# A change to a kernel

A Trainium2 kernel in raw Bass for eight cores. Each change is traced through the code before it is run; then its result is given, and at the end why.

## The inputs

From the reference program:

~~~python
D_MODEL = 1024
BATCH = 8
SEQ = 2048
DEPTH = 4
N_META = 16
EXPAND = 2
D_INNER = EXPAND * D_MODEL
POOL_WINDOWS = (2, 4, 8, 16)
N_POOL_GROUPS = len(POOL_WINDOWS)
POOL_GROUP = D_INNER // N_POOL_GROUPS
GLA_HEADS = 4
GLA_DK_TOTAL = D_INNER // 2
GLA_DK = GLA_DK_TOTAL // GLA_HEADS
GLA_DV = D_INNER // GLA_HEADS
GATE_RANK = 16
GATE_TAU = 16.0
CHUNK = 64
EPS = 1e-6
N_POOL_LAYERS = (DEPTH + 1) // 2
N_GLA_LAYERS = DEPTH // 2
GLA_IN = 2 * GLA_DK_TOTAL + 2 * D_INNER + GATE_RANK
kernel_name = "hybrid_pool_gla_meta_trunk"
def setup_inputs(seed: int = 0) -> dict:
    key = jax.random.key(seed)
    ks = jax.random.split(key, 16)
    f32 = jnp.float32
    nrm = lambda k, shape, s: jax.random.normal(k, shape, f32) * s
    return {
        "x": nrm(ks[0], (BATCH, SEQ, D_MODEL), 1.0),
        "meta": nrm(ks[1], (N_META, D_MODEL), 1.0),
        "final_norm": 1.0 + nrm(ks[2], (D_MODEL,), 0.02),
        "pool_norm": 1.0 + nrm(ks[3], (N_POOL_LAYERS, D_MODEL), 0.02),
        "pool_w_in": nrm(ks[4], (N_POOL_LAYERS, D_MODEL, 2 * D_INNER), D_MODEL ** -0.5),
        "pool_w_grp": nrm(ks[5], (N_POOL_LAYERS, N_POOL_GROUPS, POOL_GROUP, POOL_GROUP), POOL_GROUP ** -0.5),
        "pool_scale": 1.0 + nrm(ks[6], (N_POOL_LAYERS, D_INNER), 0.02),
        "pool_w_out": nrm(ks[7], (N_POOL_LAYERS, D_INNER, D_MODEL), D_INNER ** -0.5),
        "gla_norm": 1.0 + nrm(ks[8], (N_GLA_LAYERS, D_MODEL), 0.02),
        "gla_w_in": nrm(ks[9], (N_GLA_LAYERS, D_MODEL, GLA_IN), D_MODEL ** -0.5),
        "gla_w_gate2": nrm(ks[10], (N_GLA_LAYERS, GATE_RANK, GLA_DK_TOTAL), GATE_RANK ** -0.5),
        "gla_b_gate": nrm(ks[11], (N_GLA_LAYERS, GLA_DK_TOTAL), 0.1),
        "gla_head_norm": 1.0 + nrm(ks[12], (N_GLA_LAYERS, D_INNER), 0.02),
        "gla_w_out": nrm(ks[13], (N_GLA_LAYERS, D_INNER, D_MODEL), D_INNER ** -0.5),
    }
~~~

## The kernel

This version passes the check below. Parts that the changes do not touch are left out, as marked.

~~~python
from contextlib import ExitStack
import heapq
import numpy as np
import concourse.bass as bass
import concourse.mybir as mybir
from concourse.bass_utils import run_bass_kernel_spmd
F32 = mybir.dt.float32
BF16 = mybir.dt.bfloat16
AF = mybir.ActivationFunctionType
ALU = mybir.AluOpType
D = 1024
SEQ = 2048
NMETA = 16
L = SEQ + NMETA
# ... lines 15 to 19 left out
class Buf:
    __slots__ = ("name", "lw", "rd", "psum", "lo", "hi", "phase", "over")
    def __init__(self, name, psum=False, lo=None, hi=None, phase=None):
        self.name = name
        self.lw = None
        self.rd = []
        self.psum = psum
        self.lo, self.hi, self.phase = lo, hi, phase
        self.over = []
class Op:
    __slots__ = ("i", "eng", "fn", "deps", "dur", "tail", "sem", "bytes", "idx", "semval", "done", "prio", "users", "nd", "vc", "start", "lat", "port", "boost")
class Prog:
# ... lines 32 to 40 left out
        deps = {}
# ... lines 42 to 68 left out
        op.deps = deps
# ... lines 70 to 72 left out
        op.eng, op.fn, op.dur, op.tail = eng, fn, dur, tail
# ... lines 74 to 78 left out
    def op(self, eng, fn, reads, writes, dur, tail=150.0, port=False):
        o = self._new(eng, fn, reads, writes, dur, tail)
        o.port = port
        return o
    def dma(self, queue, sem, fn, reads, writes, nbytes, lat=0.0):
        op = self._new(queue, fn, reads, writes, 570.0 if queue == "pool" else 60.0, 0.0)
        op.lat = lat
        op.sem, op.bytes = sem, nbytes
        self.dsems.setdefault(sem, 0)
        return op
    def schedule(self):
# ... lines 90 to 103 left out
        def release(o):
            t = 0.0
            for d in o.deps:
                do = ops[d]
                lat = self.SEM + (self.PE_SLACK if o.eng == "pe" else 0.0)
                if do.eng == o.eng and do.sem is None:
# ... lines 110 to 117 left out
        while left:
# ... lines 119 to 149 left out
            if o.sem is None:
# ... lines 151 to 179 left out
    def place(self):
# ... lines 181 to 183 left out
        for e in ENGS:
            for o in self.order[e]:
                if o.sem is None:
                    cnt[e] += 1
                    o.idx = cnt[e]
        for o in self.seq:
            if o.sem is not None:
# ... lines 191 to 195 left out
        for o in self.seq:
            k = known[o.eng]
            waits = {}
            for d, raw in sorted(o.deps.items(), reverse=True):
                do = ops[d]
                if do.sem is None:
# ... lines 202 to 216 left out
            for key, val in waits.items():
                for d in o.deps:
                    do = ops[d]
                    dk = do.eng if do.sem is None else do.sem
# ... lines 221 to 226 left out
            if o.sem is None:
# ... lines 228 to 231 left out
            self.q[o.eng].append((waits, o))
    def emit(self, nc, E):
# ... lines 234 to 236 left out
        def replay(e, h):
            for waits, o in self.q[e]:
# ... lines 239 to 243 left out
                if o.sem is not None:
# ... lines 245 to 251 left out
        def _(h):
            replay("act", h)
        @block.vector
        def _(h):
            replay("dve", h)
        @block.gpsimd
        def _(h):
            replay("pool", h)
        @block.sync
# ... lines 261 to 269 stand in the diff
            inv[g, t] = float(w) / min(t + 1, w)
    c[:, 256:320] = inv.reshape(1, 64)
    return c
BLOCKS = [([0, 1], 0, 144)] + [([2 * k, 2 * k + 1], 144 + 256 * (k - 1), 256) for k in range(1, 8)] + [([16], 1936, 128)]
NB = len(BLOCKS)
# ... lines 275 to 282 stand in the diff
    return 0 if i == 0 else NMETA + (i - 1) * 128
# ... lines 284 to 288 left out
def build(n_layers=4):
    nc = bass.Bass("TRN2", target_bir_lowering=False, dynamic_dma_scratch_size=4096)
# ... lines 291 to 311 stand in the diff
    ones = sb("ones", [128, 128], BF16)
    invw = sb("invw", [128, 64], F32)
    vec = sb("vec", [128, 80], F32)
    nbias = sb("nbias", [128, 16], F32)
    gT = sb("gT", [128, 40], F32)
    epsc = sb("epsc", [128, 1], F32)
# ... lines 318 to 336 stand in the diff
        ("ke0", 6144, BF16, [128, 2, 256]), ("ke1", 7168, BF16, [128, 2, 256]),
# ... lines 338 to 344 left out
        ("sg1", 24192, F32, [128, 2, 256]), ("gs1", 24192, F32, [128, 2, 256]),
# ... lines 346 to 352 stand in the diff
        ("gs2", 32384, F32, [128, 2, 256]), ("gs3", 34432, F32, [128, 2, 256]),
        ("sq0", 36736, BF16, [128, 512]), ("y0", 37760, BF16, [128, 512]), ("y1", 38784, BF16, [128, 512]),
# ... lines 355 to 362 stand in the diff
    for name, lo, dtype, shape in plan:
        size = (2 if dtype == BF16 else 4) * int(np.prod(shape[1:]))
        T[name] = nc.alloc_sbuf_tensor_at(name, shape, dtype, offset=base + lo)
        b = Buf(name, lo=lo, hi=lo + size)
# ... lines 367 to 370 left out
        A[name] = b
    yTT = [nc.alloc_sbuf_tensor_at("yTT%d" % i, [128, 2, 4, 128], BF16, offset=base + 26240 + 2048 * i) for i in range(3)]
    def mm(reads, writes, lst, side=1):
        dur = 0.0
        for o_, l_, r_, st, sp_ in lst:
            dur += max(28.0, (free_n(r_) / 2.4 + 2.5) / side)
        def fn(e):
            ins = None
            for o_, l_, r_, st, sp_ in lst:
                ins = e.matmul(o_, lhsT=l_, rhs=r_, start=st, stop=sp_)
            return ins
        P.op("pe", fn, reads, writes, dur, 170.0)
    def act(reads, writes, out_, in_, func, scale=1.0, bias=0.0, psum=False):
        dur = free_n(in_) / 1.2 + (165.0 if psum else 200.0)
        for v in (scale, bias):
            if not isinstance(v, float):
                dur += 93.0
        kw = {}
        if not (isinstance(bias, float) and bias == 0.0):
            kw["bias"] = bias
        return P.op("act", lambda e: e.activation(out=out_, in_=in_, func=func, scale=scale, **kw), reads, writes, dur, 60.0)
    def dve_dur(n):
        return n / 0.96 + 150.0
    def stt(reads, writes, out_, a, s, b, op0, op1):
        P.op("dve", lambda e: e.scalar_tensor_tensor(out=out_, in0=a, scalar=s, in1=b, op0=op0, op1=op1),
             reads, writes, dve_dur(free_n(out_)) + (0.0 if isinstance(s, float) else 55.0), 40.0, not any(b_.psum for b_ in reads))
    def tt(eng, reads, writes, out_, a, b, op):
        n = free_n(out_)
        P.op(eng, lambda e: e.tensor_tensor(out=out_, in0=a, in1=b, op=op), reads, writes,
             dve_dur(n) if eng == "dve" else n * 1.95 + 180.0, 60.0, not any(b_.psum for b_ in reads))
    def copy(eng, reads, writes, out_, a):
        n = free_n(out_)
        P.op(eng, lambda e: e.tensor_copy(out=out_, in_=a), reads, writes,
             dve_dur(n) if eng == "dve" else n * 1.0 + 190.0, 60.0, eng == "pool")
    def dma(queue, sem, out_, in_, reads, writes, nbytes):
        P.dma(queue, sem, lambda q: q.dma_start(out=out_, in_=in_), reads, writes, nbytes)
    b_tri, b_iw, b_seg, b_kem, b_mtri = Buf("tri"), Buf("iw"), Buf("seg"), Buf("kem"), Buf("mtri")
    b_ones, b_eps, b_nb = Buf("ones"), Buf("eps"), Buf("nb")
# ... lines 409 to 412 left out
    P.op("pool", lambda e: e.memset(seg[:, :].rearrange("p (s m) -> p s m", s=4)[:, :, 0:1], 0.0), [], [b_seg], 200.0)
    def warm(k):
        mm([b_ones], [bank[0]], [(PS[0][:, 0:128], ones[:], ones[:], True, True) for _ in range(k)])
    pscale = lambda j, c: vec[:, 16 * j + c:16 * j + c + 1]
# ... lines 417 to 423 stand in the diff
        if after is not None:
            op.deps[after.i] = True
# ... lines 426 to 437 left out
        for _ in range(min(k, len(pend))):
            pend.pop(0)[1]()
    def load_unit(ui):
        if ui >= len(units):
            return
        li, u = units[ui]
        s = ui % 2
        W = Wt[s]
        if li % 2 == 0:
            if ui == 0:
# ... lines 448 to 453 stand in the diff
                          "Wi%d%d" % (p, q), Wb[s][p][2 * q:2 * q + 2])
# ... lines 455 to 476 left out
    def defer(k, fn):
        later.append([k, fn])
# ... lines 479 to 490 left out
    def proj_bank():
        b = projs[0][rot[0] % len(projs[0])]
        rot[0] += 1
        return b
    orot = [0]
    outs = [(4, 5, 6)]
    def out_bank():
        b = outs[0][orot[0] % len(outs[0])]
        orot[0] += 1
        return b
    statb = [7]
    def fold(ui, part):
        s = ui % 2
        W = Wt[s]
# ... lines 505 to 507 left out
        for mt in (2 * part, 2 * part + 1):
# ... lines 509 to 519 left out
    def fold_later(ui):
# ... lines 521 to 586 stand in the diff
        mm([hnTb[t_] for t_ in tiles] + [b_wglr], [bank[b]],
# ... lines 588 to 619 stand in the diff
            po = PS[b][:, 0:2 * w].rearrange("p (f m) -> p f m", f=2)
# ... lines 621 to 628 stand in the diff
        outs[0] = (4, 5, 6)
        statb[0] = 7
        for gi in range(4):
            ui = ui0 + gi
# ... lines 633 to 635 left out
            W = Wt[s]
            Wc = W[0][:, :].rearrange("p (kc n) -> p kc n", kc=8)
            Wz = W[1][:, :].rearrange("p (k kc n) -> p k kc n", k=2, kc=8)
            Wo = W[2][:, :].rearrange("p (oc n) -> p oc n", oc=4)
            def pool_block(bi, gi=gi, ui=ui, s=s, Wo=Wo, w=w, u=u, Wc=Wc, Wz=Wz):
# ... lines 641 to 659 left out
                def uproj(ks=(0, 1)):
# ... lines 661 to 667 left out
                    for k in ks:
                        b = proj_bank()
                        pu = PS[b][:, 0:2 * n].rearrange("p (f m) -> p f m", f=2)
                        mm(rd + Wb[s][0], [bank[b]],
                           [(pu[:, f, :], Wc[:, kc, (2 * k + f) * 128:(2 * k + f + 1) * 128], hnT[:, kc, c0:c0 + n], kc == 0, kc == 7)
                            for f in range(2) for kc in range(8)])
                        for f in range(2):
                            act([bank[b], b_vec], [A[Un]], U[:, 2 * k + f, 16:16 + n], pu[:, f, :], AF.Copy,
# ... lines 676 to 682 stand in the diff
                            load_unit(ui + 2)
                    e_ = 16 + n
                    steps = {2: [], 4: [("SA", "U", 14, 1), ("SB", "SA", 16, 2)],
# ... lines 686 to 692 left out
                    if w == 2:
                        fin = "SA" if bi % 2 else "SB"
                        tt("pool", [A[Un]], [A[fin]], T[fin][:, :, 16:e_], U[:, :, 15:e_ - 1], U[:, :, 16:e_], ALU.subtract)
                        if bi == 0:
                            P.op("pool", lambda e, fin=fin: e.memset(T[fin][:, :, 16:17], 0.0), [], [A[fin]], 200.0)
                        F = T[fin]
                        stt([A[fin], A[Yn]], [A[Yn]], Y[:, :, 0:n], F[:, :, 16:e_], 0.5, Y[:, :, 0:n], ALU.mult, ALU.mult)
                        defer(LAG[w], finish)
                        return
                    F = T[fin]
                    if bi == 0:
                        iw = invw[:, u * 16:u * 16 + 16].unsqueeze(1).to_broadcast([128, 4, 16])
                        tt("dve", [A[fin], b_iw], [A[fin]], F[:, :, 16:32], F[:, :, 16:32], iw, ALU.mult)
                    stt([A[fin], A[Un]], [A[fin]], F[:, :, 16:e_], F[:, :, 16:e_], 1.0 / w, U[:, :, 16:e_], ALU.mult, ALU.subtract)
                    tt("dve", [A[fin], A[Yn]], [A[Yn]], Y[:, :, 0:n], F[:, :, 16:e_], Y[:, :, 0:n], ALU.mult)
# ... lines 708 to 718 stand in the diff
            parts = [pool_block(bi) for bi in range(NB)]
            for bi, (zproj, uproj, chain) in enumerate(parts):
                if li == 0 and gi == 0:
# ... lines 722 to 751 stand in the diff
                pump(3 if bi > 1 or ui > 0 else 0)
# ... lines 753 to 758 stand in the diff
    def gla_layer(li, ui0):
        j = li // 2
        last = li == n_layers - 1
        steps = [(hd, bi) for hd in range(4) for bi in range(NB)]
        NS = len(steps)
# ... lines 764 to 766 left out
        def offs_of(bi):
# ... lines 768 to 774 stand in the diff
            return s, [W[0][:, 0:2048].rearrange("p (kc n) -> p kc n", kc=8), W[0][:, 2048:4096].rearrange("p (kc n) -> p kc n", kc=8),
                       W[1][:, :].rearrange("p (kc n) -> p kc n", kc=8), W[2][:, :].rearrange("p (kc n) -> p kc n", kc=8),
                       W[3][:, :].rearrange("p (oc n) -> p oc n", oc=4)]
        def gates(k_):
            if k_ >= NS:
                return
            hd, bi = steps[k_]
            tiles, c0, n = BLOCKS[bi]
# ... lines 783 to 839 left out
        def v(k_):
# ... lines 841 to 844 left out
            for t_, o, m in offs_of(bi):
# ... lines 846 to 854 left out
                act([bank[b]], [A[vn]], T[vn][:, :], PS[b][:, :], AF.Copy, psum=True)
        def z(k_):
            hd, bi = steps[k_]
            s, (Wq, Wk, Wv, Wz, Wo) = weights(hd)
# ... lines 859 to 865 stand in the diff
                    gn = "gs%d" % (2 * ((bi + 1) % 2) + k)
                    gs, gsb = T[gn][:, :, :].rearrange("p a b -> p (a b)"), A[gn]
                    act([bank[b]], [gsb], gs, PS[b][:, :], AF.Exp, scale=-1.0, psum=True)
                    act([gsb], [gsb], gs, gs, AF.Ln, bias=1.0)
# ... lines 870 to 872 left out
            sz, b_sz = T["sz%d" % (k_ % 3)], A["sz%d" % (k_ % 3)]
# ... lines 874 to 884 left out
        def att(k_):
            hd, bi = steps[k_]
            tiles, c0, n = BLOCKS[bi]
            par = k_ % 2
            qe, ke, am, b_am = T["qe%d" % par], T["ke%d" % par], T["am%d" % par], A["am%d" % par]
            todo = [x for x in offs_of(bi) if not (last and x[0] == 0)]
            lhs = lambda t_, o, dc: kem[:, dc, :, :].rearrange("p a b -> p (a b)") if t_ == 0 else ke[:, dc, o:o + 128]
# ... lines 892 to 898 stand in the diff
                    tt("dve", [bank[3], b_mk], [b_am], am[:, o:o + m], PS[3][:, o:o + m], mk[:, 0:m], ALU.mult)
        def core(k_, k):
            hd, bi = steps[k_]
            t_, o, m = offs_of(bi)[k]
            par = k_ % 2
            qe, am = T["qe%d" % par], T["am%d" % par]
            b_qe, b_am = A["qe%d" % par], A["am%d" % par]
            sz, b_sz = T["sz%d" % (k_ % 3)], A["sz%d" % (k_ % 3)]
# ... lines 907 to 909 left out
            if tok(bi):
# ... lines 911 to 914 left out
                st, b_st = T["st%d" % k], A["st%d" % k]
                P.op("act", lambda e: e.activation(out=T["sq0"][:], in_=PS[5][:, :], func=AF.Square, accum_out=st[:, 0:1]),
                     [bank[5]], [A["sq0"], b_st], 620.0, 60.0)
                act([b_st, b_eps], [b_st], st[:, 0:1], st[:, 0:1], AF.Ln, scale=1.0 / 512, bias=epsc[:, 0:1])
                act([b_st], [b_st], st[:, 0:1], st[:, 0:1], AF.Exp, scale=-0.5)
                gn = "gs%d" % (2 * ((bi + 1) % 2) + k)
# ... lines 921 to 926 stand in the diff
                po = PS[5][:, 0:4 * m].rearrange("p (f m) -> p f m", f=4)
                lst = []
                sn = ["Sb%d%d" % ((t_ + 1) % 2, dc) for dc in range(2)]
                for ec in range(4):
                    lst.append((po[:, ec, :], vb[:, ec * 128:(ec + 1) * 128], am[:, o:o + m], True, t_ == 0))
                    if t_ > 0:
                        for dc in range(2):
                            lst.append((po[:, ec, :], T[sn[dc]][:, ec * 128:(ec + 1) * 128], qe[:, dc, o:o + m], False, dc == 1))
# ... lines 935 to 947 stand in the diff
            if t_ == NT - 1:
# ... lines 949 to 966 left out
        def scale(k_):
            hd, bi = steps[k_]
            if tok(bi):
                return
            tiles, c0, n = BLOCKS[bi]
# ... lines 972 to 985 stand in the diff
        slot()
# ... lines 987 to 992 left out
        for k_, (hd, bi) in enumerate(steps):
# ... lines 994 to 996 left out
            if bi == 0:
                s = ui % 2
                for q in range(4):
                    wo = Wt[s][3][:, 1024 * q:1024 * q + 1024]
                    P.op("dve", lambda e, wo=wo, q=q, hd=hd: e.tensor_scalar(out=wo, in0=wo, scalar1=hnorm(j, hd * 4 + q), scalar2=None, op0=ALU.mult),
# ... lines 1002 to 1009 stand in the diff
            slot()
# ... lines 1011 to 1019 left out
            defer(1, lambda k_=k_: scale(k_))
            def finish(k_=k_, hd=hd, bi=bi, ui=ui):
                s, (Wq, Wk, Wv, Wz, Wo) = weights(hd)
# ... lines 1023 to 1039 stand in the diff
                fold_later(ui + 1)
            if bi == NB - 1:
                assert not pend
    P.op("act", lambda e: e.activation(out=epsc[:], in_=epsc[:], func=AF.Copy), [b_eps], [b_eps], 100.0)
# ... lines 1044 to 1055 stand in the diff
    for _ in range(40):
        slot()
    P.schedule()
# ... lines 1059 to 1062 left out
    for o in P.ops:
        if o.sem is not None and o.sem.startswith("out"):
# ... lines 1065 to 1073 left out
def prep_inputs(x, meta, final_norm, pool_norm, pool_w_in, pool_w_grp, pool_scale, pool_w_out,
# ... lines 1075 to 1080 left out
    for li in range(4):
        j = li // 2
        for gi in range(4):
            W = wp[4 * li + gi]
# ... lines 1085 to 1103 left out
    wglrp = np.zeros((2, 128, 8, 32), np.float32)
    wg2p = np.zeros((2, 128, 1024), np.float32)
    for j in range(2):
        vecp[:, 16 * j:16 * j + 16] = pool_scale[j].reshape(16, 128).T
        vecp[:, 32 + 16 * j:48 + 16 * j] = gla_head_norm[j].reshape(16, 128).T
        vecp[:, 64 + 8 * j:72 + 8 * j] = gla_b_gate[j].reshape(8, 128).T
        wglrp[j, :, :, 0:16] = gla_w_in[j][:, 6144:6160].reshape(8, 128, 16).transpose(1, 0, 2)
        for q in range(4):
# ... lines 1112 to 1131 stand in the diff
                             gla_norm, gla_w_in, gla_w_gate2, gla_b_gate, gla_head_norm, gla_w_out)
    if _n_layers not in _NC_CACHE:
# ... lines 1134 to 1138 left out
~~~

## The check

Each version is built for the chip and then run in the instruction-level simulator with its race detector on. The run must end, and the outputs must be finite and agree with the reference within bounds. A version can fail by a data race, a semaphore race, a deadlock, NaN or inf, wrong values, a read of memory that it has not written, or a refusal by the build. The simulator fills memory that was never written with NaN and refuses most reads of bytes that still belong to an earlier tile. The race detector takes semaphore waits and drains, with what follows from them, as order. Queue order serves between TensorE's matmuls and transposes, except in the row-tile case below; on another engine it does not order a compute instruction's write after an earlier compute instruction's read, whatever the distance. It also counts as data races, when nothing orders them, two engines on one PSUM bank and 32-partition quadrant, reads included; two matmuls from different row tiles of one tiling mode into one bank and quadrant; and two Pool instructions in which different Q7 cores both read or both write the same 16 partitions, the cores being counted from each operand's start partition. A wait on an engine's compute instruction covers its earlier compute instructions. Most reads of SBUF or PSUM bytes last written under another tensor's name are refused, padding included.

## Change 1, to the kernel above

~~~diff
--- before.py
+++ after.py
@@ -261,9 +261,10 @@
         def _(h):
             replay("sp", h)
 def host_consts():
-    c = np.zeros((128, 512), np.float32)
+    c = np.zeros((128, 384), np.float32)
     c[:, 320:336] = np.tile(np.concatenate([np.triu(np.ones((16, 16), np.float32)), np.zeros((16, 16), np.float32)]), (4, 1))
-    c[:, 0:128] = c[:, 128:256] = np.triu(np.ones((128, 128), np.float32))
+    c[:, 0:128] = np.triu(np.ones((128, 128), np.float32))
+    c[:, 128:256] = np.eye(128, dtype=np.float32)
     inv = np.ones((4, 16), np.float32)
     for g, w in enumerate(WINS):
         for t in range(16):
@@ -275,8 +276,7 @@
 BOOST = 8000.0
 LAZY = 4
 LZ = (1,)
-FT = NB - 2
-FB = NB - 2
+PEN = (1, 2, 3)
 GROUPS = (1, 3, 2, 0)
 LAG = {2: 2, 4: 2, 8: 4, 16: 4}
 def tile_col0(i):
@@ -291,21 +291,23 @@
     dt = lambda name, shape: nc.dram_tensor(name, shape, F32, kind="ExternalInput").ap()
     x = dt("x", [128, 8 * L])
     gainT = dt("gainT", [128, 40])
+    gainR = dt("gainR", [5, 1024])
     wpack = dt("wpack", [16, 128, 16384])
     vecp = dt("vecp", [128, 80])
     wglrp = dt("wglrp", [2, 128, 8 * 32])
     wg2p = dt("wg2p", [2, 128, 1024])
-    cst = dt("cst", [128, 512])
+    cst = dt("cst", [128, 384])
     out = nc.dram_tensor("out", [128, 8 * SEQ], F32, kind="ExternalOutput").ap()
     P = Prog()
     es = ExitStack()
     E = es.enter_context
     sb = lambda name, shape, dtype: E(nc.sbuf_tensor(name, shape, dtype))
     hS = sb("h", [128, 8 * L], F32)
-    hB = [hS[:, 8 * c0:8 * (c0 + n)].rearrange("p (k n) -> p k n", k=8) for _, c0, n in BLOCKS]
+    h0 = hS[:, 0:8 * BLOCKS[0][2]].rearrange("p (k n) -> p k n", k=8)
+    hT = [None] + [hS[:, 8 * c0:8 * (c0 + n)].rearrange("p (k n) -> p k n", n=D) for _, c0, n in BLOCKS[1:]]
     hnT = sb("hnT", [128, 8, L], BF16)
     Wt = [[sb("W%d%d" % (s, p), [128, 4096], BF16) for p in range(4)] for s in range(2)]
-    tri = sb("tri", [128, 256], BF16)
+    tri = sb("tri", [128, 128], BF16)
     seg = sb("seg", [128, 512], BF16)
     kem = sb("kem", [128, 2, 4, 32], BF16)
     mtri = sb("mtri", [128, 16], BF16)
@@ -318,19 +320,17 @@
     Wglr = sb("Wglr", [128, 8, 32], BF16)
     wg2 = sb("wg2", [128, 512], BF16)
     glrT = sb("glrT", [128, L], BF16)
-    sqA = sb("sqA", [128, 4, 256], F32)
-    sqh_ = [sb("sqh%d" % i, [128, 256], BF16) for i in range(2)]
-    sql_ = [sb("sql%d" % i, [128, 256], BF16) for i in range(2)]
+    gB = sb("gB", [128, D], F32)
+    nst_ = [sb("nst%d" % i, [128, 1], F32) for i in range(2)]
     PS = [E(nc.psum_tensor("ps%d" % i, [128, 512], F32)) for i in range(8)]
     bank = [Buf("bank%d" % i, psum=True) for i in range(8)]
-    hb = [Buf("h%d" % i) for i in range(NB)]
+    hb = [[Buf("h%d%d" % (i, k)) for k in range(max(1, BLOCKS[i][2] // 128))] for i in range(NB)]
     hnTb = [Buf("hnT%d" % i) for i in range(NT)]
     Wb = [[[Buf("W%d%d%d" % (s, p, q)) for q in range(4)] for p in range(4)] for s in range(2)]
     b_vec, b_gT = Buf("vec"), Buf("gT")
     b_glrT = [Buf("glrT%d" % i) for i in range(NB)]
     b_wglr, b_wg2 = Buf("wglr"), [Buf("wg2a"), Buf("wg2b")]
-    b_sqA = Buf("sqA")
-    b_sqh_, b_sql_ = [Buf("sqh0"), Buf("sqh1")], [Buf("sql0"), Buf("sql1")]
+    b_gB, b_nst = Buf("gB"), [Buf("nst0"), Buf("nst1")]
     plan = [
         ("Eq", 0, F32, [128, 2, 256]), ("Ek", 2048, F32, [128, 2, 256]),
         ("qe0", 4096, BF16, [128, 2, 256]), ("qe1", 5120, BF16, [128, 2, 256]),
@@ -346,7 +346,7 @@
         ("Y0", 26240, BF16, [128, 4, 256]), ("sz0", 26240, BF16, [128, 4, 256]),
         ("Y1", 28288, BF16, [128, 4, 256]), ("sz1", 28288, BF16, [128, 4, 256]),
         ("Y2", 30336, BF16, [128, 4, 256]), ("sz2", 30336, BF16, [128, 4, 256]),
-        ("U1", 32384, F32, [128, 4, 272]), ("onesf", 0, F32, [128, 128]), ("sqT", 22144, F32, [128, 8, 128]), ("yt", 32384, F32, [128, 4, 256]),
+        ("U1", 32384, F32, [128, 4, 272]), ("onesf", 0, F32, [128, 128]), ("grow", 512, F32, [128, 1024]), ("idn", 4608, BF16, [128, 128]), ("hn2", 5120, BF16, [128, 1024]), ("hn3", 7168, BF16, [128, 1024]), ("yt", 32384, F32, [128, 4, 256]),
         ("SA", 36736, F32, [128, 4, 272]), ("o2", 36736, BF16, [128, 4, 128]), ("o2s", 37760, F32, [128, 2, 128]),
         ("rs", 38784, F32, [128, 256]), ("os", 39808, BF16, [128, 256]), ("am0", 40320, BF16, [128, 256]),
         ("am1", 41088, BF16, [128, 256]),
@@ -355,8 +355,10 @@
         ("st0", 40832, F32, [128, 1]), ("st1", 40864, F32, [128, 1]),
         ("yT00", 26240, BF16, [128, 4, 128]), ("yT01", 27264, BF16, [128, 4, 128]), ("yT10", 28288, BF16, [128, 4, 128]),
         ("yT11", 29312, BF16, [128, 4, 128]), ("yT20", 30336, BF16, [128, 4, 128]), ("yT21", 31360, BF16, [128, 4, 128]), ("Sb10", 41600, BF16, [128, 512]), ("Sb11", 42624, BF16, [128, 512]),
+        ("hn0", 43648, BF16, [128, 1024]), ("hn1", 45696, BF16, [128, 1024]),
+        ("sqA", 43648, F32, [128, 4, 144]), ("sqh", 45952, BF16, [128, 144]), ("sql", 46240, BF16, [128, 144]),
     ]
-    ARENA = 43648
+    ARENA = 47744
     arena = sb("arena", [128, ARENA // 4], F32)
     base = nc.sbuf_base - ARENA
     A, T = {}, {}
@@ -417,7 +419,7 @@
     hnorm = lambda j, c: vec[:, 32 + 16 * j + c:32 + 16 * j + c + 1]
     def load_x(bi):
         tiles, c0, n = BLOCKS[bi]
-        dma("pool", "x%d" % bi, hS[:, 8 * c0:8 * (c0 + n)], x[:, 8 * c0:8 * (c0 + n)], [], [hb[bi]], 128 * 8 * n * 4)
+        dma("pool", "x%d" % bi, hS[:, 8 * c0:8 * (c0 + n)], x[:, 8 * c0:8 * (c0 + n)], [], hb[bi], 128 * 8 * n * 4)
     units = [(li, u) for li in range(n_layers) for u in range(4)]
     def wload(ui, p, c0, c1, dst, name, bufs, after=None):
         op = P.dma("pool", name, lambda q: q.dma_start(out=dst, in_=wpack[ui][:, c0:c1]), [], bufs, 128 * (c1 - c0) * 4)
@@ -448,6 +450,7 @@
                 wg_at[ui] = (Wt[1][2][:, 2048:4096], Wb[1][2][2:4])
                 load_x(0)
                 load_x(1)
+                dma("pool", "cst5", T["idn"][:], cst[:, 128:256], [], [A["idn"]], 65536)
                 wload(ui, 2, 0, 2048, wg_at[ui][0], "Wg", Wb[1][2][2:4])
                 def piece(p, q):
                     wload(ui, p, 4096 * p + 2048 * q, 4096 * p + 2048 * q + 2048, W[p][:, 2048 * q:2048 * q + 2048],
@@ -521,66 +524,72 @@
         if ui < len(units) and units[ui][0] % 2 == 0:
             for part in range(4):
                 defer(part + 1, lambda part=part: fold(ui, part))
-    def norm1(bi, eng="pool", after=None, direct=False):
-        tiles, c0, n = BLOCKS[bi]
-        hts = [hnTb[t_] for t_ in tiles]
+    def norm1(eng="pool"):
+        n = BLOCKS[0][2]
+        hts = [hnTb[0], hnTb[1]]
         m = n // 2
-        sqh, sql, b_sqh, b_sql = sqh_[bi % 2], sql_[bi % 2], b_sqh_[bi % 2], b_sql_[bi % 2]
-        hf = hnT[:, :, c0:c0 + n].bitcast(F32).rearrange("p (k a) m -> p k a m", a=2)
-        qa = sqA[:, :, 0:n].rearrange("p k (a m) -> p k a m", a=2)
-        if direct and bi == NB - 1:
-            act([hb[bi]], [A["sqT"]], T["sqT"][:], hB[bi][:, :, :], AF.Square)
-            return
-        op = act([hb[bi]], [b_sqA], sqA[:, :, 0:n], hB[bi][:, 0:4, :], AF.Square)
-        if after is not None:
-            op.deps[after.i] = True
-        act([hb[bi]], hts, hf, hB[bi][:, 4:8, :].rearrange("p k (a m) -> p k a m", a=2), AF.Square)
-        if direct:
-            return
-        tt(eng, [b_sqA] + hts, hts, hf, qa, hf, ALU.add)
+        sqA, sqh, sql = T["sqA"], T["sqh"], T["sql"]
+        hf = hnT[:, :, 0:n].bitcast(F32).rearrange("p (k a) m -> p k a m", a=2)
+        qa = sqA[:, :, :].rearrange("p k (a m) -> p k a m", a=2)
+        act(hb[0], [A["sqA"]], sqA[:, :, :], h0[:, 0:4, :], AF.Square)
+        act(hb[0], hts, hf, h0[:, 4:8, :].rearrange("p k (a m) -> p k a m", a=2), AF.Square)
+        tt(eng, [A["sqA"]] + hts, hts, hf, qa, hf, ALU.add)
         tt(eng, hts, hts, hf[:, 0:2], hf[:, 0:2], hf[:, 2:4], ALU.add)
         tt(eng, hts, hts, hf[:, 0], hf[:, 0], hf[:, 1], ALU.add)
-        sh, sl = [t_[:, 0:n].rearrange("p (a m) -> p a m", a=2) for t_ in (sqh, sql)]
-        act(hts, [b_sqh], sh, hf[:, 0], AF.Copy)
-        tt(eng, hts + [b_sqh], [b_sql], sl, hf[:, 0], sh, ALU.subtract)
-    halves = {bi: [Buf("fin0"), Buf("fin1")] for bi in (NB - 2, NB - 1)}
-    def norm2(li, bi):
-        tiles, c0, n = BLOCKS[bi]
-        hts = [hnTb[t_] for t_ in tiles]
-        k_ = bi % 2
-        sqh, sql, b_sqh, b_sql = sqh_[k_], sql_[k_], b_sqh_[k_], b_sql_[k_]
+        sh, sl = [t_[:, :].rearrange("p (a m) -> p a m", a=2) for t_ in (sqh, sql)]
+        act(hts, [A["sqh"]], sh, hf[:, 0], AF.Copy)
+        tt(eng, hts + [A["sqh"]], [A["sql"]], sl, hf[:, 0], sh, ALU.subtract)
+    def norm2(nl):
+        n = BLOCKS[0][2]
+        hts = [hnTb[0], hnTb[1]]
+        sqh, sql = T["sqh"], T["sql"]
         sbk = proj_bank() if statb[0] is None else statb[0]
-        if li == n_layers and bi >= FB:
-            hf = hnT[:, :, c0:c0 + n].bitcast(F32).rearrange("p (k a) m -> p k a m", a=2)
-            onesf = T["onesf"]
-            if bi == NB - 1:
-                mm([A["sqT"], A["onesf"]], [bank[sbk]], [(PS[sbk][:, 0:n], onesf[:], T["sqT"][:, k, :], k == 0, k == 7) for k in range(8)], 0.25)
-            else:
-                mm([b_sqA, A["onesf"]] + hts, [bank[sbk]], [(PS[sbk][:, 0:n], onesf[:], sqA[:, k, 0:n], k == 0, False) for k in range(4)]
-                   + [(PS[sbk][:, 0:n].rearrange("p (a m) -> p a m", a=2), onesf[:], hf[:, k], False, k == 3) for k in range(4)], 0.25)
-        else:
-            mm([b_sqh, b_sql, b_ones], [bank[sbk]], [(PS[sbk][:, 0:n], ones[:], sqh[:, 0:n], True, False),
-                                                     (PS[sbk][:, 0:n], ones[:], sql[:, 0:n], False, True)])
+        mm([A["sqh"], A["sql"], b_ones], [bank[sbk]], [(PS[sbk][:, 0:n], ones[:], sqh[:, 0:n], True, False),
+                                                       (PS[sbk][:, 0:n], ones[:], sql[:, 0:n], False, True)])
         r = PS[sbk][:, 0:n]
         b_rb = bank[sbk]
         act([b_rb, b_eps], [b_rb], r, r, AF.Ln, scale=1.0 / D, bias=epsc[:, 0:1], psum=True)
         act([b_rb], [b_rb], r, r, AF.Exp, scale=-0.5, psum=True)
-        if li < n_layers:
-            for kc in range(8):
-                stt([hb[bi], b_rb, b_gT], hts, hnT[:, kc, c0:c0 + n], hB[bi][:, kc, :], gT[:, li * 8 + kc:li * 8 + kc + 1], r,
-                    ALU.mult, ALU.mult)
-        else:
-            a0 = max(c0, NMETA)
-            o0 = a0 - c0
-            for kc in range(8):
-                stt([hb[bi], b_rb, b_gT], [halves[bi][kc // 4] if bi >= FT else hb[bi]], hB[bi][:, kc, o0:n], hB[bi][:, kc, o0:n], gT[:, 32 + kc:33 + kc], r[:, o0:n],
-                    ALU.mult, ALU.mult)
-                if bi >= FT and kc % 4 == 3:
-                    dma("sp", "out%d%d" % (bi, kc // 4), out[:, 8 * (a0 - NMETA):8 * (c0 + n - NMETA)].rearrange("p (k n) -> p k n", k=8)[:, kc - 3:kc + 1, :],
-                        hB[bi][:, kc - 3:kc + 1, o0:n], [halves[bi][kc // 4]], [], 128 * 4 * n * 4)
-            ov = out[:, 8 * (a0 - NMETA):8 * (c0 + n - NMETA)].rearrange("p (k n) -> p k n", k=8)
-            if bi < FT:
-                dma("sp", "out%d" % (bi % 4), ov, hB[bi][:, :, o0:n], [hb[bi]], [], 128 * 8 * n * 4)
+        o0 = 0 if nl < 4 else NMETA
+        for kc in range(8):
+            o_ = hnT[:, kc, 0:n] if nl < 4 else h0[:, kc, o0:n]
+            stt(hb[0] + [b_rb, b_gT], hts if nl < 4 else hb[0], o_, h0[:, kc, o0:n], gT[:, nl * 8 + kc:nl * 8 + kc + 1], r[:, o0:n],
+                ALU.mult, ALU.mult)
+        if nl == 4:
+            dma("sp", "out0", out[:, 0:8 * (n - NMETA)].rearrange("p (k n) -> p k n", k=8), h0[:, :, o0:n], hb[0], [], 128 * 8 * (n - NMETA) * 4)
+    nrot = [0]
+    def norm_t(nl, bi):
+        tiles, c0, n = BLOCKS[bi]
+        for k, t_ in enumerate(tiles):
+            i = nrot[0]
+            nrot[0] += 1
+            hname = "hn%d" % (i % (4 if nl == 0 else 2))
+            hn, b_hn, st, b_st = T[hname], A[hname], nst_[i % 2], b_nst[i % 2]
+            hk, b_hk = hT[bi][:, k, :], hb[bi][k]
+            P.op("act", lambda e, hn=hn, hk=hk, st=st: e.activation(out=hn[:, :], in_=hk, func=AF.Square, accum_out=st[:, 0:1]),
+                 [b_hk], [b_hn, b_st], 1250.0, 60.0)
+            act([b_st, b_eps], [b_st], st[:, 0:1], st[:, 0:1], AF.Ln, scale=1.0 / D, bias=epsc[:, 0:1])
+            act([b_st], [b_st], st[:, 0:1], st[:, 0:1], AF.Exp, scale=-0.5)
+            if nl == 4:
+                stt([b_hk, b_st, b_gB], [b_hk], hk, hk, st[:, 0:1], gB[:, :], ALU.mult, ALU.mult)
+                dma("sp", "out%d" % (1 + i % 4), out[:, D * (t_ - 1):D * t_], hk, [b_hk], [], 128 * D * 4)
+                continue
+            stt([b_hk, b_st, b_gB], [b_hn], hn[:, :], hk, st[:, 0:1], gB[:, :], ALU.mult, ALU.mult)
+            c = c0 + 128 * k
+            if nl == 0 and bi in PEN:
+                for g in range(2):
+                    b = out_bank()
+                    mm([b_hn, A["idn"]], [bank[b]],
+                       [(PS[b][:, 128 * q:128 * q + 128], hn[:, 512 * g + 128 * q:512 * g + 128 * q + 128], T["idn"][:, :], True, True) for q in range(4)])
+                    src = PS[b][:, :].rearrange("p (q m) -> p q m", q=4)
+                    if g:
+                        act([bank[b]], [hnTb[t_]], hnT[:, 4 * g:4 * g + 4, c:c + 128], src, AF.Copy, psum=True)
+                    else:
+                        copy("dve", [bank[b]], [hnTb[t_]], hnT[:, 4 * g:4 * g + 4, c:c + 128], src)
+            else:
+                P.dma("sp", hname, lambda q, hn=hn, c=c: q.dma_start_transpose(out=hnT[:, :, c:c + 128], in_=hn[:, :]), [b_hn], [hnTb[t_]], 400000, 200.0)
+    def gain_load(nl):
+        dma("sp", "gB", gB[:, :], gainR[nl:nl + 1, :].to_broadcast([128, D]), [], [b_gB], 128 * D * 4)
     def glr_block(bi):
         tiles, c0, n = BLOCKS[bi]
         b = proj_bank() if statb[0] is None else statb[0]
@@ -588,32 +597,35 @@
            [(PS[b][32 * q:32 * q + 32, 0:n], Wglr[:, 2 * q + e_, :], hnT[:, 2 * q + e_, c0:c0 + n], e_ == 0, e_ == 1)
             for e_ in range(2) for q in range(4)], 2)
         act([bank[b]], [b_glrT[bi]], glrT[:, c0:c0 + n], PS[b][:, 0:n], AF.Copy, psum=True)
-    def lazy(li, step, second):
-        bi = LAZY + step - second
-        if li - 1 not in LZ or not LAZY <= bi < NB:
-            return
-        if second:
-            norm2(li, bi)
-        else:
-            norm1(bi)
+    def lazy(li, step):
+        bi = LAZY + step
+        if li - 1 in LZ and bi < NB:
+            norm_t(li, bi)
     def after_block(li, bi):
         if li in LZ and bi >= LAZY:
             return
-        norm1(bi, "pool", None, li == n_layers - 1 and bi >= FB)
-        def rest():
-            norm2(li + 1 if li + 1 < n_layers else 4, bi)
-            if li + 1 < n_layers and (li + 1) % 2 == 1:
-                defer(2, lambda: glr_block(bi))
-        defer(3, rest)
+        nl = li + 1 if li + 1 < n_layers else 4
+        gated = nl < n_layers and nl % 2 == 1
+        if bi == 0:
+            norm1()
+            def rest():
+                norm2(nl)
+                if gated:
+                    defer(2, lambda: glr_block(bi))
+            defer(3, rest)
+        else:
+            norm_t(nl, bi)
+            if gated:
+                defer(4, lambda: glr_block(bi))
     def gla_consts(j):
-        dma("pool", "wglr", Wglr[:, :, :], wglrp[j].rearrange("p (kc n) -> p kc n", kc=8), [hb[NB - 1]], [b_wglr], 128 * 8 * 32 * 4)
+        dma("pool", "wglr", Wglr[:, :, :], wglrp[j].rearrange("p (kc n) -> p kc n", kc=8), hb[NB - 1], [b_wglr], 128 * 8 * 32 * 4)
         for hd in range(2):
             load_wg2(j, hd)
     def load_wg2(j, hd):
         k = hd % 2
         dma("pool", "wg2%d" % k, wg2[:, k * 256:(k + 1) * 256], wg2p[j][:, hd * 256:(hd + 1) * 256], [b_wglr], [b_wg2[k]], 128 * 1024)
-    def resid(bi, Wo, wb, y, yb, lo):
-        tiles, c0, n = BLOCKS[bi]
+    def resid(Wo, wb, y, yb, lo):
+        n = BLOCKS[0][2]
         w = n - lo
         for g in range(4):
             b = out_bank()
@@ -621,8 +633,15 @@
             mm(yb + wb, [bank[b]],
                [(po[:, f, :], Wo[:, kc, (2 * g + f) * 128:(2 * g + f + 1) * 128], y(kc), kc == 0, kc == 3)
                 for f in range(2) for kc in range(4)])
-            hh = hB[bi][:, 2 * g:2 * g + 2, lo:n]
-            tt("dve", [bank[b], hb[bi]], [hb[bi]], hh, hh, po, ALU.add)
+            hh = h0[:, 2 * g:2 * g + 2, lo:n]
+            tt("dve", [bank[b]] + hb[0], hb[0], hh, hh, po, ALU.add)
+    def resid_t(bi, Wo, wb, y, yb):
+        for k in range(len(BLOCKS[bi][0])):
+            for g in range(2):
+                b = out_bank()
+                mm(yb[k] + wb, [bank[b]], [(PS[b][:, :], y(kc, k), Wo[:, kc, 512 * g:512 * g + 512], kc == 0, kc == 3) for kc in range(4)])
+                hh = hT[bi][:, k, 512 * g:512 * g + 512]
+                tt("dve", [bank[b], hb[bi][k]], [hb[bi][k]], hh, hh, PS[b][:, :], ALU.add)
     def pool_layer(li, ui0):
         j = li // 2
         projs[0] = (0, 1, 2, 3)
@@ -676,7 +695,10 @@
                                 scale=pscale(j, u * 4 + 2 * k + f), psum=True)
                 def chain():
                     def finish():
-                        resid(bi, Wo, Wb[s][2], lambda kc: Y[:, kc, 0:n], [A[Yn]], 0)
+                        if bi == 0:
+                            resid(Wo, Wb[s][2], lambda kc: Y[:, kc, 0:n], [A[Yn]], 0)
+                        else:
+                            resid_t(bi, Wo, Wb[s][2], lambda kc, k: Y[:, kc, 128 * k:128 * k + 128], [[A[Yn]]] * 2)
                         if gi == 3:
                             after_block(li, bi)
                         if bi == NB - 1:
@@ -708,11 +730,10 @@
                     defer(LAG[w], finish)
                 return zproj, uproj, chain
             if li == 0 and gi == 0:
-                norm1(0, "dve")
-                norm2(0, 0)
+                norm1("dve")
+                norm2(0)
                 warm(130)
-                norm1(1, "dve")
-                norm2(0, 1)
+                norm_t(0, 1)
                 for part in range(4):
                     fold(0, part)
             assert not [x for x in pend if x[0] == ui]
@@ -722,30 +743,26 @@
                     if bi == 0:
                         uproj()
                         P.boost = BOOST
-                        norm1(2, "dve")
+                        norm_t(0, 2)
                         P.boost = 0.0
                         slot()
                         parts[1][1]()
                         P.boost = BOOST
-                        norm2(0, 2)
-                        norm1(3)
+                        norm_t(0, 3)
                         P.boost = 0.0
                         zproj()
                     else:
                         if bi > 1:
                             uproj()
-                            if bi + 1 < NB:
-                                norm2(0, bi + 1)
                             if bi + 2 < NB:
-                                norm1(bi + 2)
+                                norm_t(0, bi + 2)
                             slot()
                         zproj()
                 else:
                     zproj()
                     slot()
                     if gi == 0:
-                        lazy(li, bi, 1)
-                        lazy(li, bi, 0)
+                        lazy(li, bi)
                     uproj()
                 slot()
                 chain()
@@ -753,6 +770,8 @@
                 if bi == 4:
                     assert len([x for x in pend if x[0] == ui + 1]) <= 4 or units[ui + 1][0] % 2
                     fold_later(ui + 1)
+                if gi == 1 and bi == 0:
+                    gain_load(li + 1)
                 if gi == 1 and bi == 0 and li + 1 < n_layers:
                     gla_consts((li + 1) // 2)
     kds = [[[Buf("kd%d%d%d" % (p_, dc, i_)) for i_ in range(2)] for dc in range(2)] for p_ in range(2)]
@@ -768,7 +787,7 @@
             tiles, c0, n = BLOCKS[bi]
             return [(t_, tile_col0(t_) - c0, NMETA if t_ == 0 else 128) for t_ in tiles]
         def tok(bi):
-            return BLOCKS[bi][2] == 256
+            return bi > 0
         def weights(hd):
             s = (ui0 + hd) % 2
             W = Wt[s]
@@ -859,7 +878,7 @@
             tiles, c0, n = BLOCKS[bi]
             rd = [hnTb[t_] for t_ in tiles]
             if tok(bi):
-                for k in range(2):
+                for k in range(len(tiles)):
                     b = proj_bank()
                     o = 128 * k
                     mm(rd + Wb[s][2], [bank[b]], [(PS[b][:, :], hnT[:, kc, c0 + o:c0 + o + 128], Wz[:, kc, :], kc == 0, kc == 7) for kc in range(8)])
@@ -892,7 +911,8 @@
             mm([A["ke%d" % par], A["qe%d" % par]] + ([b_kem] if bi == 0 else []), [bank[3]],
                [(PS[3][:, o:o + m], lhs(t_, o, dc), qe[:, dc, o:o + m], dc == 0, dc == 1) for t_, o, m in todo for dc in range(2)])
             if n == 256:
-                tt("dve", [bank[3], b_tri], [b_am], am[:, 0:n], PS[3][:, 0:n], tri[:, 0:n], ALU.mult)
+                tt("dve", [bank[3], b_tri], [b_am], am[:, 0:n].rearrange("p (t m) -> p t m", t=2), PS[3][:, 0:n].rearrange("p (t m) -> p t m", t=2),
+                   tri[:, :].unsqueeze(1).to_broadcast([128, 2, 128]), ALU.mult)
             else:
                 for t_, o, m in todo:
                     mk, b_mk = (mtri, b_mtri) if t_ == 0 else (tri, b_tri)
@@ -921,6 +941,11 @@
                 y, b_y = T["y%d" % k], A["y%d" % k]
                 stt([bank[5], b_st, A[gn]], [b_y], y[:, :], PS[5][:, :], st[:, 0:1], T[gn][:, :, :].rearrange("p a b -> p (a b)"), ALU.mult, ALU.mult)
                 yn = "yT%d%d" % (k_ % 3, k)
+                if last and k_ == NS - 1:
+                    b = proj_bank()
+                    mm([b_y, A["idn"]], [bank[b]], [(PS[b][:, 128 * q:128 * q + 128], y[:, 128 * q:128 * q + 128], T["idn"][:, :], True, True) for q in range(4)])
+                    act([bank[b]], [A[yn]], yTT[k_ % 3][:, k, :, :], PS[b][:, :].rearrange("p (q m) -> p q m", q=4), AF.Copy, psum=True)
+                    return
                 P.dma("sp", yn, lambda q: q.dma_start_transpose(out=yTT[k_ % 3][:, k, :, :], in_=y[:, :]), [b_y], [A[yn]], 131072, 200.0)
                 return
             if not (last and t_ == 0):
@@ -935,13 +960,8 @@
                 mm([A[vn], b_am, b_qe] + ([A[x] for x in sn] if t_ > 0 else []), [bank[5]], lst)
                 act([bank[5]], [A["o2"]], o2[:, :, 0:m], po, AF.Square, psum=True)
                 tt("dve", [bank[5], b_sz], [A["yt"]], yt[:, :, o:o + m], po, sz[:, :, o:o + m], ALU.mult)
-                if not (last and hd == 3 and bi >= FT):
-                    tt("pool", [A["o2"]], [A["o2s"]], o2s[:, :, 0:m], o2[:, 0:2, 0:m], o2[:, 2:4, 0:m], ALU.add)
-                    tt("pool", [A["o2s"]], [A["os"]], os[:, o:o + m], o2s[:, 0, 0:m], o2s[:, 1, 0:m], ALU.add)
-        def rowsum(k_, k):
-            hd, bi = steps[k_]
-            t_, o, m = offs_of(bi)[k]
-            mm([A["o2"], b_ones], [bank[3]], [(PS[3][:, o:o + m], ones[:], T["o2"][:, ec, 0:m], ec == 0, ec == 3) for ec in range(4)])
+                tt("pool", [A["o2"]], [A["o2s"]], o2s[:, :, 0:m], o2[:, 0:2, 0:m], o2[:, 2:4, 0:m], ALU.add)
+                tt("pool", [A["o2s"]], [A["os"]], os[:, o:o + m], o2s[:, 0, 0:m], o2s[:, 1, 0:m], ALU.add)
         def kv(k_, k):
             hd, bi = steps[k_]
             t_, o, m = offs_of(bi)[k]
@@ -972,14 +992,10 @@
             lo = NMETA if last and bi == 0 else 0
             sz, b_sz = T["sz%d" % (k_ % 3)], A["sz%d" % (k_ % 3)]
             yt, os, rs = T["yt"], T["os"], T["rs"]
-            direct = last and hd == 3 and bi >= FT
-            if direct:
-                rowsum(k_, len(tiles) - 1)
-            else:
-                mm([A["os"], b_ones], [bank[3]], [(PS[3][:, lo:n], ones[:], os[:, lo:n], True, True)])
+            mm([A["os"], b_ones], [bank[3]], [(PS[3][:, lo:n], ones[:], os[:, lo:n], True, True)])
             act([bank[3], b_eps], [A["rs"]], rs[:, lo:n], PS[3][:, lo:n], AF.Ln, scale=1.0 / 512, bias=epsc[:, 0:1], psum=True)
             act([A["rs"]], [A["rs"]], rs[:, lo:n], rs[:, lo:n], AF.Exp, scale=-0.5)
-            tt("dve" if direct and bi == NB - 1 else "pool", [A["yt"], A["rs"]], [b_sz], sz[:, :, lo:n], yt[:, :, lo:n],
+            tt("pool", [A["yt"], A["rs"]], [b_sz], sz[:, :, lo:n], yt[:, :, lo:n],
                rs[:, lo:n].unsqueeze(1).to_broadcast([128, 4, n - lo]), ALU.mult)
         gates(0)
         qk(0, 0)
@@ -1002,8 +1018,7 @@
                          [Wb[s][3][q], b_vec], [Wb[s][3][q]], 450.0, 40.0)
             slot()
             if hd == 0:
-                lazy(li, bi, 1)
-                lazy(li, bi, 0)
+                lazy(li, bi)
             att(k_)
             v(k_)
             kv(k_, 0)
@@ -1023,17 +1038,19 @@
                 n = BLOCKS[bi][2]
                 lo = NMETA if last and bi == 0 else 0
                 if tok(bi):
-                    resid(bi, Wo, Wb[s][3], lambda kc: yTT[k_ % 3][:, :, kc, :], [A["yT%d0" % (k_ % 3)], A["yT%d1" % (k_ % 3)]], 0)
+                    resid_t(bi, Wo, Wb[s][3], lambda kc, k: yTT[k_ % 3][:, k, kc, :], [[A["yT%d%d" % (k_ % 3, k)]] for k in range(2)])
                 else:
                     sz = T["sz%d" % (k_ % 3)]
-                    resid(bi, Wo, Wb[s][3], lambda kc: sz[:, kc, lo:n], [A["sz%d" % (k_ % 3)]], lo)
+                    resid(Wo, Wb[s][3], lambda kc: sz[:, kc, lo:n], [A["sz%d" % (k_ % 3)]], lo)
                 if hd == 3:
                     after_block(li, bi)
                 if bi == NB - 1:
                     load_unit(ui + 2)
             defer(4 if tok(bi) else 2, finish)
-            if last and k_ == NS - 1:
-                P.op("dve", lambda e: e.memset(T["onesf"][:], 1.0), [], [A["onesf"]], 150.0)
+            if hd == 1 and bi == 4:
+                gain_load(li + 1)
+            if last and k_ == NS - 3:
+                dma("pool", "cst5", T["idn"][:], cst[:, 128:256], [], [A["idn"]], 65536)
             pump(2)
             if bi == 4:
                 assert len([x for x in pend if x[0] == ui + 1]) <= 8
@@ -1044,12 +1061,17 @@
     dma("sp", "gT", gT[:], gainT[:, :], [], [b_gT], 20480)
     dma("sp", "vec", vec[:], vecp[:, :], [], [b_vec], 40960)
     dma("sp", "cst3", invw[:], cst[:, 256:320], [], [b_iw], 32768)
+    dma("sp", "grow", T["grow"][0:1, :], gainR[0:1, :], [], [A["grow"]], 4096)
+    P.op("dve", lambda e: e.memset(T["onesf"][0:1, :], 1.0), [], [A["onesf"]], 150.0)
+    for g in range(2):
+        mm([A["onesf"], A["grow"]], [bank[4 + g]], [(PS[4 + g][:, :], T["onesf"][0:1, :], T["grow"][0:1, 512 * g:512 * g + 512], True, True)], 0.25)
+        copy("dve", [bank[4 + g]], [b_gB], gB[:, 512 * g:512 * g + 512], PS[4 + g][:, :])
     warm(140)
     load_unit(0)
-    dma("pool", "cst2", tri[:], cst[:, 0:256], [hb[NB - 1]], [b_tri], 131072)
-    dma("pool", "cst4", mtri[:], cst[:, 320:336], [hb[NB - 1]], [b_mtri], 8192)
+    dma("pool", "cst2", tri[:], cst[:, 0:128], hb[NB - 1], [b_tri], 65536)
+    dma("pool", "cst4", mtri[:], cst[:, 320:336], hb[NB - 1], [b_mtri], 8192)
     P.op("dve", lambda e: e.tensor_scalar(out=nbias[:], in0=vec[:, 64:80], scalar1=-1.0, scalar2=None, op0=ALU.mult),
-         [b_vec, hb[3]], [b_nb], 100.0)
+         [b_vec] + hb[3], [b_nb], 100.0)
     load_unit(1)
     for li in range(n_layers):
         (pool_layer if li % 2 == 0 else gla_layer)(li, 4 * li)
@@ -1112,20 +1134,21 @@
             wg2p[j, 32 * q:32 * q + 16] = gla_w_gate2[j]
     norms = [f(pool_norm)[0], f(gla_norm)[0], f(pool_norm)[1], f(gla_norm)[1], f(final_norm).reshape(-1)]
     gainT = np.concatenate([g.reshape(8, 128).T for g in norms], axis=1)
-    shared = {"gainT": np.ascontiguousarray(gainT), "cst": host_consts(),
+    shared = {"gainT": np.ascontiguousarray(gainT), "gainR": np.ascontiguousarray(np.stack([g.reshape(-1) for g in norms])), "cst": host_consts(),
               "wpack": wp, "vecp": vecp, "wglrp": wglrp.reshape(2, 128, 256), "wg2p": wg2p}
     xs, mt = f(x), f(meta)
     xr = []
     for b in range(xs.shape[0]):
-        full = np.concatenate([mt, xs[b]], axis=0).T.reshape(8, 128, L).transpose(1, 0, 2)
-        xr.append(np.ascontiguousarray(np.concatenate([full[:, :, c0:c0 + n].reshape(128, 8 * n) for _, c0, n in BLOCKS], axis=1)))
+        full = np.concatenate([mt, xs[b]], axis=0)
+        parts = [full[0:BLOCKS[0][2]].T.reshape(8, 128, -1).transpose(1, 0, 2).reshape(128, -1)]
+        parts += [full[c0:c0 + n].reshape(n // 128, 128, D).transpose(1, 0, 2).reshape(128, -1) for _, c0, n in BLOCKS[1:]]
+        xr.append(np.ascontiguousarray(np.concatenate(parts, axis=1)))
     return shared, xr
 def tokens_of(o):
-    parts = []
-    for _, c0, n in BLOCKS:
-        a, b = max(c0, NMETA) - NMETA, c0 + n - NMETA
-        parts.append(o[:, 8 * a:8 * b].reshape(128, 8, b - a))
-    return np.concatenate(parts, axis=2).transpose(2, 1, 0).reshape(SEQ, D)
+    n0 = BLOCKS[0][2] - NMETA
+    first = o[:, 0:8 * n0].reshape(128, 8, n0).transpose(2, 1, 0).reshape(n0, D)
+    rest = o[:, 8 * n0:].reshape(128, -1, D).transpose(1, 0, 2).reshape(SEQ - n0, D)
+    return np.concatenate([first, rest], axis=0)
 def kernel(x, meta, final_norm, pool_norm, pool_w_in, pool_w_grp, pool_scale, pool_w_out,
            gla_norm, gla_w_in, gla_w_gate2, gla_b_gate, gla_head_norm, gla_w_out, _n_layers=4, _cores=8):
     shared, xr = prep_inputs(x, meta, final_norm, pool_norm, pool_w_in, pool_w_grp, pool_scale, pool_w_out,
~~~

### Trace

1. Hunks in order.
 - `host_consts`: 384 columns, tri once, identity in 128:256.
 - Constants: `PEN` comes in, `FT`/`FB` go.
 - Inputs: `gainR` is new, `cst` is narrower. `hS` is token-major except block 0, and `tri` has 128 columns.
 - SBUF: `sqA`, `sqh_`, `sql_` go; `gB` and `nst_` come. `hb` becomes a list per block.
 - Plan: `grow` 512, `idn` 4608, `hn2` 5120, `hn3` 7168, `hn0` 43648, `hn1` 45696, `sqA`/`sqh`/`sql` at 43648 up. ARENA is 47744.
 - `load_unit`: DMA into `idn`.
 - `norm1`/`norm2` serve block 0 only; `norm_t` and `gain_load` are new; `lazy`, `after_block`, `resid`, `resid_t` follow.
 - Pool layer: calls rearranged, `gain_load` at gi 1.
 - GLA: `tok` is bi > 0, the mask is broadcast, the last step transposes on TensorE, `rowsum` is gone, `idn` is reloaded at `k_ == NS - 3`.
 - Prologue: `gB` built by a K=1 matmul. Host packing and unpacking follow.

2. Space, in bytes per partition. h 66048, hnT 33024, W 65536, tri 256, seg 1024, kem 512, mtri 32, ones 256, invw 256, vec 320, nbias 64, gT 160, epsc 32 padded, Wglr 512, wg2 1024, glrT 4128, gB 4096, nst 64 padded, arena 47744. The sum is 225088. The active 229376 less the declared scratch of 4096 leaves 225280, so at most 192 spare. The printed allocations fit narrowly; any constants the builder keeps are not printed.

3. Is `gB` written before its first read? `onesf` row 0 (memset) and `grow` row 0 (DMA) feed a matmul with contraction 1 into banks 4 and 5, fp32 into 512 columns, one bank each. Two DVE copies fill columns 0:512 and 512:1024. Both steps name their buffers. `grow` occupies 512 to 4608 and `idn` starts at 4608, so they are disjoint. This holds.

4. Is each gain the right one when read? Layer 0 norms use gain 0; `gain_load(1)` comes at gi 1, after all nl=0 norms of gi 0. The lazy norms of layer 2 run at gi 0 with gain 2, loaded in layer 1 at `hd == 1 and bi == 4`; `gain_load(3)` comes at gi 1 of layer 2. The order is consistent.

5. Layout. Block 1 has c0 144, n 256, so `hT[1]` takes 2048 columns as [2, 1024] and the host packs token 144+128k+p the same way. `resid_t` gives PS[b] = y(kc, k).T @ Wo, tokens by 512 features, added to the matching slice. For block 8, `len(BLOCKS[8][0])` is 1, so k stays 0. The output offset `D * (t_ - 1)` for t_=2 is 1024 = 8*(144-16), where the block 0 part ends. Values agree.

6. `norm_t`: the accumulator `st` feeds Ln and Exp through `b_st`, each a named dependency. `hn` first receives the squares, then the scaled row under the same name. The transposed copy writes hnT from banks 4 to 6 on DVE and ACT, both PSUM-capable. The other blocks use DMA transpose from sp, bf16, 128 partitions, on one stream with the yT transposes. `sqA` ends at 45952, `sqh` at 46240, `sql` at 46528: mutually disjoint, overlapping hn0 and hn1, which are rewritten before each use.

7. The first `idn` load: written in `load_unit(0)`, read for PEN blocks 1, 2, 3 in layer 0. It overlaps `qe0` (4096 to 5120), a GLA buffer, so layer 1 later takes those bytes. The placement of U0 and SB is in left-out lines. The early use shows no conflict in what is printed.

8. The second `idn` load: is `qe0` dead by then? NB is 1+7+1 = 9, so NS = 36. The load is issued in iteration `k_ == NS - 3` = 33:
 `dma("pool", "cst5", T["idn"][:], cst[:, 128:256], [], [A["idn"]], 65536)`.
 `idn` is [128, 128] bf16: 256 bytes, 4608 to 4864. `qe0` is [128, 2, 256] bf16 from 4096: dc=0 holds 4096 to 4608, dc=1 holds 4608 to 5120. So `idn` is exactly `qe0[:, 1, 0:128]`.

9. Who uses `qe0` after iteration 33? `att(k_)` takes `par = k_ % 2`. Step 33 uses qe1; step 34 (bi 7, n 256) has 34 % 2 = 0, hence `qe0`; step 35 uses qe1. In iteration 34 `att(34)` multiplies `lhs(t_, o, dc)` by `qe[:, dc, o:o + m]`; at o=0, m=128, dc=1 it reads bytes 4608 to 4864.

10. Could hidden placement of the `qk` calls save this? Step 34's queries must be written before `att(34)`.
 - Written in iteration 33 ahead of the load, as `gates(0)`, `qk(0, 0)` before the loop suggests: the load replaces `qe0[:, 1, 0:128]`, and `att(34)` reads as `qe0` bytes last written as `idn`.
 - Written after the load: `qe0` overwrites the identity, and step 35's transpose `T["idn"][:, :]` reads bytes last written as `qe0`, with no further load.
 Each order ends in a read under a foreign name.

11. Could dependency tracking repair it? Buffers carry `over`, and tracked overlap would only order the accesses, which excludes a race but keeps the sequence. The scheduler may move the DMA, yet if its edges are kept it stays between the same writer and reader. Contents stay wrong in either order.

12. Remaining places. The broadcast of `tri` is a stride-0 read, with PSUM as the only PSUM input. `tok` for bi 8 writes gs2/gs3 by `(bi + 1) % 2` = 1 and reads the same. Step 35's ACT writes yTT under the combined tensor name, as the DMA does. Nothing earlier fails in the printed lines.

13. Weighing: the overlap of `idn` with live `qe0` is met on every schedule, late in the last layer. Wrong values would be its effect on the output, but the refused read comes first. The tight space sum is the lesser risk. The forecast is a refused read of another tensor's bytes.

Verdict before the run: it reads memory that it has not written, or goes out of bounds (chance of passing: 9 in 100).

### Result

The version read memory that it had not written, or went out of bounds.

~~~text
RuntimeError: Attempt to read data for sbuf tensor sqh_107 (id: 97) accessed memory that's potentially conflicting with
  - hn1_105 (line 367, 
~~~

## Trying a fix

The message, cut after "line 367,", says that a read of `sqh` (45952 to 46240) met bytes of `hn1` (45696 to 47744). `after_block` runs `norm1()` for block 0, which fills `sqh` and `sql`, but leaves `norm2(nl)` to `defer(3, rest)`. Block 1 likely finishes in between; its `norm_t(nl, 1)` writes `hn1` over both. Step 6 missed this: the overlap set it off. The at most 192 spare bytes cannot hold the 576 of `sqh` and `sql`, so with these offsets `norm2` must directly follow `norm1`, as in layer 0's prologue. The late `idn` load repeats the slip, as steps 8 to 10 found: 4608 to 4864 lies in `qe0`, which step 34 still needs. It belongs at the end of iteration 34, the last use of `qe0`.

~~~diff
--- before.py
+++ after.py
@@ -609,9 +609,7 @@
         if bi == 0:
             norm1()
-            def rest():
-                norm2(nl)
-                if gated:
-                    defer(2, lambda: glr_block(bi))
-            defer(3, rest)
+            norm2(nl)
+            if gated:
+                defer(5, lambda: glr_block(bi))
         else:
             norm_t(nl, bi)
@@ -1050,5 +1048,5 @@
             if hd == 1 and bi == 4:
                 gain_load(li + 1)
-            if last and k_ == NS - 3:
+            if last and k_ == NS - 2:
                 dma("pool", "cst5", T["idn"][:], cst[:, 128:256], [], [A["idn"]], 65536)
             pump(2)
~~~

No `hn1` write can be recorded between `norm1` and `norm2`, and the tracked overlaps hold that order. The identity now lands after `att(34)` and, likely, after both `core(34, k)` calls; step 35 uses `qe1`, so `idn` survives until its transpose. No space is added. The earlier `norm2` changes the bank rotation, which dependencies cover. The main risk is a further fault in the GLA layers, which the first failure hid, or a left-out use of these bytes. Chance of passing: 68 in 100.

The patched version passed the check.

The run confirms both moves together; neither was run alone, and the patched version was not run on a chip. The patch cures the fault, giving up the three slots between `norm1` and `norm2` for block 0. "`norm2` must directly follow `norm1`" is too strong: it need only be traced before the next write of `hn1`. In the last group of a pool layer the printed loop calls `slot()` twice a block, so block 1's `finish` falls two slots after block 0's, ahead of `defer(3, rest)`; the body of `slot` and the last `qe0` use are in left-out lines.

## Why change 1 failed

The deciding rule comes from the check: most reads of bytes last written under another tensor's name are refused, and this read of `sqh` was. Tracked overlap only orders the accesses as traced. Before the change `sqh_` and `sql_` were tensors of their own, two of each, so their contents outlived the deferral. By the code's addresses a chip would sum foreign bytes into block 0's norm: harm (not run).

The trace in hindsight. Right outcome, wrong cause: steps 8 to 10 decided on `idn` over `qe0`. Step 6 is false in closing the overlap with "which are rewritten before each use": that covers `hn0` and `hn1`, while `sqh` and `sql` have to survive until `norm2`. Step 12 is false in "Nothing earlier fails in the printed lines", and names `gs3` for bi 8, whose one tile uses only `gs2`. The 225088 bytes of step 2 recount correctly, and the patched version, which adds none, builds and passes. The arithmetic of steps 8 and 9 holds, and step 10 covers both places that the left-out `qk` calls could take, before or after the load. That makes the `idn` load a second hazard by the printed code. The first run stopped before it, and the patched version moved it, so no run met it.

To carry over. When scratch buffers are laid over each other, check each one's lifetime from write to last read, deferred reads included, against every writer traced in between; tracked overlap orders accesses but does not preserve contents.
